# A change to a kernel

A Trainium2 kernel in Tile. Each change is traced through the code before it is run; then its result is given, and at the end why.

## The inputs

From the reference program:

~~~python
D_MODEL = 1024
BATCH = 1
SEQ = 512
DEPTH = 1
PLE_DIM = 256
RET_HEADS = 4
RET_QK_DIM = 256
RET_V_DIM = 512
RET_CHUNK = 128
MLA_HEADS = 8
MLA_NOPE_DIM = 128
MLA_ROPE_DIM = 64
MLA_QK_DIM = MLA_NOPE_DIM + MLA_ROPE_DIM
MLA_V_DIM = 128
MLA_Q_LORA = 384
MLA_KV_LORA = 256
ATTN_BLOCK = 128
D_FF = 4 * D_MODEL
ROPE_BASE = 10000.0
RMS_EPS = 1e-6
RET_QK_W = RET_HEADS * RET_QK_DIM
RET_V_W = RET_HEADS * RET_V_DIM
MLA_V_W = MLA_HEADS * MLA_V_DIM
IN_SIZES = (RET_QK_W, RET_QK_W, RET_V_W, RET_V_W, MLA_Q_LORA, MLA_KV_LORA, MLA_ROPE_DIM, D_MODEL, D_MODEL)
IN_WIDTH = sum(IN_SIZES)
kernel_name = "hybrid_retention_mla_gated_block"
_drawn_inputs = setup_inputs
def setup_inputs(seed: int = 0) -> dict:
    key = jax.random.key(seed)
    ks = jax.random.split(key, 24)
    def dense(k, shape, fan_in):
        return jax.random.normal(k, shape, jnp.float32) * (fan_in ** -0.5)
    def gain(k, n):
        return 1.0 + 0.05 * jax.random.normal(k, (DEPTH, n), jnp.float32)
    x = jax.random.normal(ks[0], (BATCH, SEQ, D_MODEL), jnp.float32)
    p = jax.random.normal(ks[1], (DEPTH, BATCH, SEQ, PLE_DIM), jnp.float32)
    offset = jax.random.randint(ks[2], (BATCH, 1), 0, 1024, dtype=jnp.int32)
    positions = offset + jnp.arange(SEQ, dtype=jnp.int32)[None, :]
    return {
        "x": x,
        "p": p,
        "positions": positions,
        "norm_mix": gain(ks[3], D_MODEL),
        "w_in": dense(ks[4], (DEPTH, D_MODEL, IN_WIDTH), D_MODEL),
        "ret_norm": gain(ks[5], RET_V_W),
        "q_lat_norm": gain(ks[6], MLA_Q_LORA),
        "kv_lat_norm": gain(ks[7], MLA_KV_LORA),
        "w_uq": dense(ks[8], (DEPTH, MLA_Q_LORA, MLA_HEADS * MLA_QK_DIM), MLA_Q_LORA),
        "w_ukv": dense(ks[9], (DEPTH, MLA_KV_LORA, MLA_HEADS * (MLA_NOPE_DIM + MLA_V_DIM)), MLA_KV_LORA),
        "q_norm": gain(ks[10], MLA_QK_DIM),
        "k_norm": gain(ks[11], MLA_QK_DIM),
        "w_br": dense(ks[12], (DEPTH, RET_V_W, D_MODEL), RET_V_W),
        "w_bm": dense(ks[13], (DEPTH, MLA_V_W, D_MODEL), MLA_V_W),
        "w_o": dense(ks[14], (DEPTH, D_MODEL, D_MODEL), D_MODEL),
        "norm_mlp": gain(ks[15], D_MODEL),
        "w_up": dense(ks[16], (DEPTH, D_MODEL, D_FF), D_MODEL),
        "w_down": dense(ks[17], (DEPTH, D_FF, D_MODEL), D_FF),
        "norm_ple": gain(ks[18], D_MODEL),
        "w_ple_gate": dense(ks[19], (DEPTH, D_MODEL, D_MODEL), D_MODEL),
        "w_ple": dense(ks[20], (DEPTH, PLE_DIM, D_MODEL), PLE_DIM),
    }
def setup_inputs(seed=0):
    import zlib
    import numpy as np
    out = dict(_drawn_inputs(seed))
    spreads = {}
    factors = {'ret_norm': 14.997,
     'q_lat_norm': 8.0,
     'kv_lat_norm': 8.0,
     'q_norm': 8.0,
     'k_norm': 8.0,
     'norm_ple': 61.116,
     'norm_mlp': 3.755}
    for name, (base, spread) in spreads.items():
        noise = np.random.default_rng([zlib.crc32(name.encode()), seed]).standard_normal(out[name].shape)
        drawn = base * np.exp(spread * noise) if base else spread * noise
        out[name] = __import__('jax').numpy.asarray(drawn.astype(out[name].dtype))
    for name, factor in factors.items():
        out[name] = (out[name] * factor).astype(out[name].dtype)
    return out
~~~

## The kernel

This version passes the check below.

~~~python
from contextlib import ExitStack
import numpy as np
import concourse.bass as bass
import concourse.tile as tile
from concourse import mybir
from concourse._compat import with_exitstack
F32 = mybir.dt.float32
F32R = mybir.dt.float32r
I32 = mybir.dt.int32
AF = mybir.ActivationFunctionType
ALU = mybir.AluOpType
AX = mybir.AxisListType
P = 128
S = 512
D = 1024
RH, RQK, RV = 4, 256, 512
MH, NOPE, ROPE, VD = 8, 128, 64, 128
QL, KVL = 384, 256
QKD = NOPE + ROPE
DFF = 4096
EPS = 1e-6
O_RQ, O_RK, O_RV, O_RG, O_CQ, O_CKV, O_KR, O_GR, O_GM = 0, 1024, 2048, 4096, 6144, 6528, 6784, 6848, 7872
G_MIX, G_RET, G_QL, G_KVL, G_QN, G_QA, G_QB, G_KN, G_KR, G_MLP, G_PLE, G_N = (
    0, 8, 24, 27, 29, 30, 31, 32, 33, 34, 42, 50)
C_ID, C_MASK, C_IND, C_INVR, C_INVM, C_SGN, C_N = 0, 128, 256, 260, 261, 262, 263
NDYN, NW, NRAW, AHEAD = 63, 3, 3, 1
def _tiles(w, rows, cols):
    m = w[rows][:, cols]
    nk = m.shape[0] // P
    return m.reshape(nk, P, m.shape[1]).transpose(1, 0, 2).reshape(P, nk * m.shape[1])
def _rng(a, n):
    return np.arange(a, a + n)
def chunk_specs():
    spec = {}
    def add(key, name, rows, cols):
        spec[key] = (len(rows) // P * len(cols), lambda w: _tiles(w[name], rows, cols))
    half = ROPE // 2
    cat = np.concatenate
    kr = cat([_rng(O_KR, half), _rng(O_KR + half, half), _rng(O_KR + half, half), _rng(O_KR, half)])
    first = cat([_rng(O_CKV, KVL), kr])
    full = _rng(0, D)
    for k in range(8):
        add(("a1", k), "w_in", _rng(k * P, P), first)
    for n in range(3):
        add(("cq", n), "w_in", full, _rng(O_CQ + n * P, P))
    for h in range(MH):
        spec["kq", h] = (2 * P + 3 * P, lambda w, h=h: cat([
            _tiles(w["w_ukv"], _rng(0, KVL), _rng(h * 256, P)), _tiles(w["w_uq"], _rng(0, QL), _rng(h * QKD, P))], axis=1))
    for p in range(4):
        add(("v", p), "w_ukv", _rng(0, KVL), cat([_rng(h * 256 + P, P) for h in (2 * p, 2 * p + 1)]))
    for gq in range(2):
        ac = cat([_rng((4 * gq + i) * QKD + NOPE, half) for i in range(4)])
        add(("qr", gq), "w_uq", _rng(0, QL), cat([ac, ac + half]))
    for n in range(8):
        add(("gr", n), "w_in", full, _rng(O_GR + n * P, P))
        for k in range(2):
            add(("gm", n, k), "w_in", _rng(k * S, S), _rng(O_GM + n * P, P))
        for key, name in (("bm", "w_bm"), ("o", "w_o"), ("pg", "w_ple_gate")):
            add((key, n), name, full, _rng(n * P, P))
    for h in range(RH):
        for key, o in (("rq", O_RQ), ("rk", O_RK)):
            for n in range(2):
                if h:
                    add((key, h, n), "w_in", full, _rng(o + h * RQK + n * P, P))
                else:
                    for k in range(2):
                        add((key, h, n, k), "w_in", _rng(k * S, S), _rng(o + h * RQK + n * P, P))
        for k in range(4):
            add(("rv", h, k), "w_in", _rng(2 * k * P, 2 * P), _rng(O_RV + h * RV, RV))
            add(("rg", h, k), "w_in", full, _rng(O_RG + h * RV + k * P, P))
            add(("br", h, k), "w_br", _rng(h * RV, RV), _rng(2 * k * P, 2 * P))
    for gg in range(2):
        for n in range(16):
            add(("up", gg, n), "w_up", full, _rng((16 * gg + n) * P, P))
        for n in range(8):
            for k in range(2):
                add(("dn", gg, n, k), "w_down", _rng((16 * gg + 8 * k) * P, D), _rng(n * P, P))
    for n in range(2):
        add(("ple", n), "w_ple", _rng(0, 256), _rng(4 * n * P, 4 * P))
    return spec
def constants():
    c = np.zeros((P, C_N), np.float32)
    c[:, C_ID:C_ID + P] = np.eye(P)
    c[:, C_MASK:C_MASK + P] = np.where(np.tril(np.ones((P, P))) > 0, 0.0, -1e30)
    for i in range(4):
        c[32 * i:32 * i + 32, C_IND + i] = 1.0
    c[:, C_INVR] = 10000.0 ** (-np.arange(128, dtype=np.float64) / 128)
    c[:, C_INVM] = np.tile(10000.0 ** (-np.arange(32, dtype=np.float64) / 32), 4)
    c[64:96, C_SGN] = -1.0
    c[96:128, C_SGN] = 1.0
    log_g = np.log1p(-np.exp2(-5.0 - np.arange(RH)))
    diff = (np.arange(640) - 128)[None, :] - np.arange(P)[:, None]
    dec = np.where(diff >= 0, np.exp(np.maximum(diff, 0)[None] * log_g[:, None, None]), 0.0) * RQK ** -0.5
    return c, dec.astype(np.float32)
@with_exitstack
def trunk_layer(ctx: ExitStack, tc: tile.TileContext, xT, pT, pos, gains, const, decay, wstream, outT):
    nc = tc.nc
    cpool = ctx.enter_context(tc.tile_pool(name="cpool", bufs=1))
    dyn = ctx.enter_context(tc.tile_pool(name="dyn", bufs=NDYN))
    wpool = ctx.enter_context(tc.tile_pool(name="wpool", bufs=NW))
    small = ctx.enter_context(tc.tile_pool(name="small", bufs=3))
    psum = ctx.enter_context(tc.tile_pool(name="psum", bufs=8, space=bass.MemoryType.PSUM))
    TT, STT, TS = nc.vector.tensor_tensor, nc.vector.scalar_tensor_tensor, nc.vector.tensor_scalar
    ACT = nc.scalar.activation
    def MM(*a, **k):
        return tc.keep_in_program_order(nc.tensor.matmul(*a, **k))
    def T(name, dtype=F32):
        return dyn.tile([P, S], dtype, tag="t", name=name)
    def B(name):
        return psum.tile([P, S], F32, tag="ps", name=name)
    def sm(name, m=4, keep=False):
        return small.tile([P, m], F32, tag=name if keep else f"s_{name}", name=name, bufs=1 if keep else 2)
    cst = cpool.tile([P, C_N], F32, tag="cst", name="cst")
    gn = cpool.tile([P, G_N], F32, tag="gn", name="gn")
    ones = cpool.tile([P, 32], F32, tag="ones", name="ones")
    maskr = cpool.tile([P, 3 * P], F32R, tag="maskr", name="maskr")
    identr = cpool.tile([P, P], F32R, tag="identr", name="identr")
    ath = cpool.tile([P, 1408], F32R, tag="ath", name="ath")
    atl = cpool.tile([P, 1408], F32R, tag="atl", name="atl")
    ident = cst[:, C_ID:C_ID + P]
    def g(col):
        return gn[:, col:col + 1]
    def at(j):
        o, n = ((640, 512), (256, 384), (1152, 256), (0, 256))[j]
        return ath[:, o:o + n], atl[:, o:o + n]
    spec = chunk_specs()
    offset, o = {}, 0
    for key, (width, _) in spec.items():
        offset[key] = o
        o += P * width
    steps, wt = [], {}
    def step(key, fn, *args):
        steps.append((key, fn, args))
    def load_chunk(key):
        width, o = spec[key][0], offset[key]
        nm = "_".join(str(x) for x in key)
        raw = wpool.tile([P, width], F32, tag="wraw", name="wr_" + nm, padded_shape=[P, 1024], bufs=NRAW)
        nc.sync.dma_start(raw, wstream[o:o + P * width].rearrange("(p c) -> p c", p=P))
        hi = wpool.tile([P, width], F32R, tag="whi", name="wh_" + nm, padded_shape=[P, 1024])
        lo = wpool.tile([P, width], F32R, tag="wlo", name="wl_" + nm, padded_shape=[P, 1024])
        ACT(hi, raw, AF.Copy)
        TT(lo, raw, hi.bitcast(F32), op=ALU.subtract)
        wt[key] = (hi, lo)
    def run_steps():
        order = list(dict.fromkeys(k for k, _, _ in steps if k is not None))
        assert set(order) == set(spec), set(order) ^ set(spec)
        rank = {k: i for i, k in enumerate(order)}
        loaded = len(wt)
        for key, fn, args in steps:
            if key is not None:
                while loaded < min(len(order), rank[key] + 1 + AHEAD):
                    load_chunk(order[loaded])
                    loaded += 1
                fn(wt[key], *args)
            else:
                fn(*args)
    def mm3(ps, stat, mov, first, last):
        (sh, sl), (mh, ml) = stat, mov
        MM(ps, sl, mh, start=first, stop=False)
        MM(ps, sh, ml, start=False, stop=False)
        MM(ps, sh, mh, start=False, stop=last)
    def cut(pair, a, n=P):
        return pair[0][:, a:a + n], pair[1][:, a:a + n]
    def split(src, name, scale=None, hi=None, lo=None):
        hi = T(name + "h", F32R) if hi is None else hi
        lo = T(name + "l", F32R) if lo is None else lo
        if scale is None:
            ACT(hi, src, AF.Copy)
            TT(lo, src, hi.bitcast(F32), op=ALU.subtract)
        else:
            ACT(hi, src, AF.Copy, scale=scale)
            STT(lo, src, scale, hi.bitcast(F32), op0=ALU.mult, op1=ALU.subtract)
        return hi, lo
    def proj(ps, acts, w, base=0, stride=P, k0=0, k1=None):
        n = len(acts)
        for k in range(k0, n if k1 is None else k1):
            mm3(ps, cut(w, base + (k - k0) * stride), acts[k], k == 0, k == n - 1)
        return ps
    def rsqrt(y, a, m):
        t = sm(f"nt{m}", m)
        TS(y.bitcast(I32), a.bitcast(I32), 1, None, op0=ALU.logical_shift_right)
        TS(y.bitcast(I32), y.bitcast(I32), -1, 0x5F3759DF, op0=ALU.mult, op1=ALU.add)
        for _ in range(3):
            TT(t, y, y, op=ALU.mult)
            STT(t, t, -0.5, a, op0=ALU.mult, op1=ALU.mult)
            STT(y, t, 1.5, y, op0=ALU.add, op1=ALU.mult)
    def stats(st, sq, rows=P, mov=None, first=True, last=True):
        mov = ones[0:rows, 0:1] if mov is None else mov
        for b in range(4):
            MM(st[:, b], sq[0:rows, b * P:b * P + P], mov, start=first and b == 0, stop=last and b == 3,
               skip_group_check=True)
    def blocks(ps, c):
        return ps[:, 0:4 * c].rearrange("p (b c) -> p b c", c=c)
    def bcast(ps, col):
        for b in range(4):
            MM(ps[:, b * P:b * P + P], col(b).to_broadcast((P, P)), ident, is_transpose=True, start=b == 0,
               stop=b == 3, skip_group_check=True)
        return ps
    V = {}
    nc.scalar.dma_start(gn, gains)
    posi = dyn.tile([P, S], I32, tag="t", name="posi")
    nc.gpsimd.dma_start(cst, const)
    nc.gpsimd.dma_start(posi, pos.partition_broadcast(P))
    xs, xg = [], []
    for k in range(8):
        t = T(f"x{k}")
        nc.sync.dma_start(t, xT[:, k])
        xs.append(t)
        if k < 3:
            load_chunk(("a1", k))
            xg.append(split(t, f"xg{k}", g(G_MIX + k)))
    nc.vector.memset(ones, 1.0)
    nc.vector.memset(ath[:, 0:P].bitcast(F32), 0.0)
    nc.vector.memset(atl[:, 0:P].bitcast(F32), 0.0)
    nc.vector.memset(maskr.bitcast(F32), 0.0)
    def first_products(w, k):
        if k == 0:
            V["pA"] = [B(f"pA{n}") for n in range(3)]
        if k >= 3:
            xg.append(split(xs[k], f"xg{k}", g(G_MIX + k)))
        for n in range(3):
            mm3(V["pA"][n], cut(w, n * P), xg[k], k == 0, k == 7)
        ACT(xs[k], xs[k], AF.Square)
        if k:
            TT(xs[0], xs[0], xs[k], op=ALU.add)
    def latent_kv():
        V["ckv"] = [split(V["pA"][n], f"ckv{n}", g(G_KVL + n)) for n in range(2)]
        sq = [T(f"sqkv{n}") for n in range(2)]
        for n in range(2):
            ACT(sq[n], V["pA"][n], AF.Square)
        sqk, kz = T("sqkr"), T("kz")
        ACT(sqk[0:ROPE], V["pA"][2][0:ROPE], AF.Square)
        ACT(kz, V["pA"][2], AF.Copy, scale=g(G_KR))
        TT(sq[0], sq[0], sq[1], op=ALU.add)
        V.update(sqkv=sq[0], sqkr=sqk, kz=kz)
    def latent_q(w, n):
        ps = proj(B(f"pcq{n}"), xg, w)
        V.setdefault("cq", []).append(split(ps, f"cq{n}", g(G_QL + n)))
        sq = T(f"sqcq{n}")
        ACT(sq, ps, AF.Square)
        if n:
            TT(V["sqcq"], V["sqcq"], sq, op=ALU.add)
        else:
            V["sqcq"] = sq
    def mean_rsqrt(name, st, n):
        a, r = sm(name + "a"), sm(name, keep=True)
        TS(a, st.rearrange("p b c -> p (b c)"), 1.0 / n, EPS, op0=ALU.mult, op1=ALU.add)
        rsqrt(r, a, 4)
        return r, a
    def x_stats():
        st = blocks(B("stx"), 1)
        stats(st, xs[0])
        V["rx"], _ = mean_rsqrt("rx", st, D)
        V["rx2"] = sm("rx2", keep=True)
        TT(V["rx2"], V["rx"], V["rx"], op=ALU.mult)
    def kv_stats():
        rx, rx2 = V["rx"], V["rx2"]
        pr = bcast(B("prx"), lambda b: rx[:, b:b + 1])
        V["rbc"] = T("rbc")
        ACT(V["rbc"], pr, AF.Copy)
        ps = B("stkv")
        st = blocks(ps, 2)
        stats(st[:, :, 0:1], V["sqkv"], last=False)
        stats(st[:, :, 1:2], V["sqkr"], ROPE, first=False)
        akv, rkv, rho = sm("akv"), sm("rkv"), sm("rho", keep=True)
        TT(akv, st[:, :, 0], rx2, op=ALU.mult)
        TS(akv, akv, 1.0 / KVL, EPS, op0=ALU.mult, op1=ALU.add)
        rsqrt(rkv, akv, 4)
        TT(rho, akv, rkv, op=ALU.mult)
        TT(rkv, rkv, rx, op=ALU.mult)
        V["f2"], V["f1"] = (sm(n, 16, keep=True).rearrange("p (b c) -> p b c", c=4) for n in ("f2", "f1"))
        V["skr"] = sm("skr", keep=True)
        for i in range(2):
            TT(V["f2"][:, :, i], rkv, rkv, op=ALU.mult)
            nc.vector.tensor_copy(V["f1"][:, :, i], rkv)
        TT(V["skr"], st[:, :, 1], rx2, op=ALU.mult)
        V["rho"] = rho
    def q_stats():
        st = blocks(B("stcq"), 1)
        stats(st, V["sqcq"])
        acq, rcq = sm("acq"), sm("rcq")
        TT(acq, st[:, :, 0], V["rx2"], op=ALU.mult)
        TS(acq, acq, 1.0 / QL, EPS, op0=ALU.mult, op1=ALU.add)
        rsqrt(rcq, acq, 4)
        TT(rcq, rcq, V["rx"], op=ALU.mult)
        for i in (2, 3):
            TT(V["f2"][:, :, i], rcq, rcq, op=ALU.mult)
            TS(V["f1"][:, :, i], rcq, QKD ** -0.5, None, op0=ALU.mult)
    def trig(name, posf, inv):
        ang, kf, c_, s_ = T(name + "a"), T(name + "k"), T(name + "c"), T(name + "s")
        TS(ang, posf, inv, None, op0=ALU.mult)
        TS(kf, ang, 1.0 / (2 * np.pi), 12582912.0, op0=ALU.mult, op1=ALU.add)
        TS(kf, kf, 12582912.0, None, op0=ALU.subtract)
        rest = 2 * np.pi
        for bits in (7, 7, 7, 0):
            e = np.floor(np.log2(rest))
            part = float(np.float32(rest))
            if bits:
                part = float(np.floor(rest / 2.0 ** (e - bits + 1)) * 2.0 ** (e - bits + 1))
            STT(ang, kf, -part, ang, op0=ALU.mult, op1=ALU.add)
            rest -= part
        TS(ang, ang, 3.1415925, -3.1415925, op0=ALU.min, op1=ALU.max)
        return ang, c_, s_
    def mask_parts():
        ACT(maskr[:, P:2 * P], cst[:, C_MASK:C_MASK + P], AF.Copy)
        ACT(identr, ident, AF.Copy)
    def sincos(ang, c_, s_):
        tc.keep_in_program_order(ACT(s_, ang, AF.Sin))
        tc.keep_in_program_order(ACT(c_, ang, AF.Sin, scale=0.5))
        ACT(c_, c_, AF.Square)
        TS(c_, c_, -2.0, 1.0, op0=ALU.mult, op1=ALU.add)
        return c_, s_
    def angles():
        posf = T("posf")
        nc.vector.tensor_copy(posf, posi)
        V["posf"] = posf
        V["am"] = trig("tm", posf, cst[:, C_INVM:C_INVM + 1])
    def tables():
        V["cm"], V["sn"] = sincos(*V["am"])
    def ret_angles():
        V["ar"] = trig("tr", V["posf"], cst[:, C_INVR:C_INVR + 1])
    def ret_sincos():
        V["cr"], V["sr"] = sincos(*V["ar"])
    def ret_tables():
        for key in ("cr", "sr"):
            TT(V[key], V[key], V["rbc"], op=ALU.mult)
    def rotary_key():
        prh = bcast(B("prho"), lambda b: V["rho"][:, b:b + 1])
        t1, t2, kr, kz = T("t1"), T("t2"), T("krot"), V["kz"]
        TT(t1[0:64], kz[0:64], V["cm"][0:64], op=ALU.mult)
        STT(t2[0:64], kz[64:128], cst[64:128, C_SGN:C_SGN + 1], V["sn"][64:128], op0=ALU.mult, op1=ALU.mult)
        TT(t1[0:64], t1[0:64], t2[0:64], op=ALU.add)
        TT(kr[0:64], t1[0:64], prh[0:64], op=ALU.mult)
        TT(kr[64:128], t1[0:64], prh[0:64], op=ALU.mult)
        V["kp"] = split(kr, "kp")
    H = [dict() for _ in range(MH)]
    zm, mo = [None] * 8, [None] * MH
    def kq_head(w, h):
        for key, acts, base, gain in (("k", V["ckv"], 0, G_KN), ("q", V["cq"], 2 * P, G_QN)):
            ps = proj(B(f"p{key}{h}"), acts, w, base)
            H[h][key] = split(ps, f"{key}{h}", g(gain))
            H[h]["sq" + key] = T(f"sq{key}{h}")
            ACT(H[h]["sq" + key], ps, AF.Square)
    def value_pair(w, p):
        v = []
        for bb in range(2):
            ps = B(f"pv{p}{bb}")
            hi, lo = T(f"v{p}{bb}h", F32R), T(f"v{p}{bb}l", F32R)
            for i in range(2):
                b = 2 * bb + i
                for k in range(2):
                    c = slice(i * 256, i * 256 + 256)
                    mm3(ps[:, c], cut(V["ckv"][k], b * P), cut(w, k * 256, 256), k == 0, k == 1)
            for i in range(2):
                b = 2 * bb + i
                c = slice(i * 256, i * 256 + 256)
                v.append(split(ps[:, c], None, V["f1"][:, b, 0:1], hi=hi[:, c], lo=lo[:, c]))
        H[2 * p]["v"] = [cut(x, 0) for x in v]
        H[2 * p + 1]["v"] = [cut(x, P) for x in v]
    def query_rotary(w, gq):
        cm, sn = V["cm"], V["sn"]
        pa = proj(B(f"pqa{gq}"), V["cq"], w, 0, 2 * P)
        pb = proj(B(f"pqb{gq}"), V["cq"], w, P, 2 * P)
        sa, sb = T(f"sa{gq}"), T(f"sb{gq}")
        ACT(sa, pa, AF.Square)
        ACT(sb, pb, AF.Square)
        o1, o2, t1, t2 = T(f"o1{gq}"), T(f"o2{gq}"), T(f"qt1{gq}"), T(f"qt2{gq}")
        STT(o1, pa, g(G_QA), cm, op0=ALU.mult, op1=ALU.mult)
        STT(t2, pa, g(G_QA), sn, op0=ALU.mult, op1=ALU.mult)
        STT(t1, pb, g(G_QB), sn, op0=ALU.mult, op1=ALU.mult)
        STT(o2, pb, g(G_QB), cm, op0=ALU.mult, op1=ALU.mult)
        TT(o1, o1, t1, op=ALU.subtract)
        TT(o2, o2, t2, op=ALU.add)
        TT(sa, sa, sb, op=ALU.add)
        h1, l1 = split(o1, f"qr1{gq}")
        h2, l2 = split(o2, f"qr2{gq}")
        for i in range(4):
            t = dyn.tile([P, S], F32R, tag="qp", name=f"qp{gq}{i}", bufs=6)
            for j, srct in enumerate((h1, h2, l1, l2)):
                nc.sync.dma_start(t[32 * j:32 * j + 32].bitcast(F32), srct[32 * i:32 * i + 32].bitcast(F32))
            H[4 * gq + i]["qp"] = t
        V["sa"] = sa
    def rotary_stats(gq):
        st = blocks(B(f"sqr{gq}"), 4)
        stats(st, V["sa"], mov=cst[:, C_IND:C_IND + 4])
        for i in range(2):
            ad = sm(f"ad{i}", 16).rearrange("p (b c) -> p b c", c=4)
            for c in range(2):
                nc.vector.tensor_copy(ad[:, :, c], V["skr"])
            TT(ad[:, :, 2:4], st[:, :, 2 * i:2 * i + 2], V["f2"][:, :, 2:4], op=ALU.mult)
            V["ad", 2 * gq + i] = ad
    def pair_sums(p):
        ps = B(f"sums{p}")
        for i, (h, key) in enumerate(((2 * p, "sqk"), (2 * p + 1, "sqk"), (2 * p, "sqq"), (2 * p + 1, "sqq"))):
            MM(ps[32 * i:32 * i + 32], ones, H[h][key], start=True, stop=True, tile_position=(0, 32 * i),
               skip_group_check=True)
        V["sums", p] = T(f"sums{p}")
        ACT(V["sums", p], ps, AF.Copy)
    def pair_stats(p):
        sums, ps = V["sums", p], B(f"st{p}")
        for b in range(4):
            MM(ps[:, b * P:b * P + P], sums[:, b * P:b * P + P], ident, is_transpose=True, start=b == 0, stop=b == 3,
               skip_group_check=True)
        st = ps.rearrange("p (b c r) -> p b c r", b=4, r=32)[:, :, :, 0]
        a, r, nsc = sm("ha", 16), sm("hr", 16), sm("nsc", 8)
        ab, rb = (t.rearrange("p (b c) -> p b c", c=4) for t in (a, r))
        nb = nsc.rearrange("p (b c) -> p b c", c=2)
        TT(ab, st, V["f2"], op=ALU.mult)
        TT(ab, ab, V["ad", p], op=ALU.add)
        TS(a, a, 1.0 / QKD, EPS, op0=ALU.mult, op1=ALU.add)
        rsqrt(r, a, 16)
        TT(rb, rb, V["f1"], op=ALU.mult)
        TS(nb, rb[:, :, 2:4], -1.0, None, op0=ALU.mult)
        for i in range(2):
            H[2 * p + i].update(rk=rb[:, :, i:i + 1], rq=rb[:, :, 2 + i:3 + i], nsc=nb[:, :, i])
    def head_factor(h):
        d = H[h]
        pb = bcast(B(f"pbk{h}"), lambda b: d["rk"][:, b])
        d["kf"] = T(f"kf{h}")
        ACT(d["kf"], pb, AF.Copy)
    def scores(h):
        d = H[h]
        (qh, ql), (kh, kl), (kph, kpl), qp = d["q"], d["k"], V["kp"], d["qp"]
        pr = wpool.tile([P, 1280], F32, tag="prob", name=f"p{h}", bufs=2)
        mx, ng, sums, rs = sm("mx"), sm("ng"), sm("sums"), sm("rs")
        cols = []
        for b in range(4):
            N, used = max(256, (b + 1) * P), (b + 1) * P
            bs = slice(b * P, b * P + P)
            ps = B(f"sc{h}{b}")
            MM(ps[:, 0:N], ql[:, bs], kh[:, 0:N], start=True, stop=False)
            MM(ps[:, 0:N], qh[:, bs], kl[:, 0:N], start=False, stop=False)
            MM(ps[:, 0:N], qp[:, bs], kpl[:, 0:N], start=False, stop=False)
            MM(ps[:, 0:N], qp[:, bs], kph[:, 0:N], start=False, stop=False)
            MM(ps[:, 0:N], qh[:, bs], kh[:, 0:N], start=False, stop=False)
            if b:
                MM(ps[:, N - 256:N], identr, maskr[:, 0:256], start=False, stop=True)
            else:
                MM(ps[:, 0:256], identr, maskr[:, P:P + 256], start=False, stop=True)
            o = b * (b + 1) // 2 * P
            p = pr[:, o:o + used]
            nc.vector.tensor_tensor_reduce(out=p, in0=ps[:, 0:used], in1=d["kf"][:, 0:used], scale=1.0, scalar=-3e38,
                                           op0=ALU.mult, op1=ALU.max, accum_out=mx[:, b:b + 1])
            cols.append(p)
        for b0, b1 in ((0, 2), (2, 4)):
            TT(ng[:, b0:b1], mx[:, b0:b1], d["nsc"][:, b0:b1], op=ALU.mult)
            for b in range(b0, b1):
                ACT(cols[b], cols[b], AF.Exp, bias=ng[:, b:b + 1], scale=d["rq"][:, b], accum_out=sums[:, b:b + 1])
            nc.vector.reciprocal(rs[:, b0:b1], sums[:, b0:b1])
            for b in range(b0, b1):
                TS(cols[b], cols[b], rs[:, b:b + 1], None, op0=ALU.mult)
        d["p"] = cols
    def transposes(h):
        pr = H[h]["p"]
        for nm, js, dst in (("a", (3, 1), 128), ("b", (0,), 640), ("c", (2,), 1152)):
            ps = B(f"pt{h}{nm}")
            o = 0
            for j in js:
                for b in range(j, 4):
                    MM(ps[:, o:o + P], pr[b][:, j * P:j * P + P], ident, is_transpose=True, start=o == 0,
                       stop=j == js[-1] and b == 3, skip_group_check=True)
                    o += P
            split(ps[:, 0:o], None, hi=ath[:, dst:dst + o], lo=atl[:, dst:dst + o])
    def attend(h):
        ps = B(f"mo{h}")
        for j in range(4):
            N = max(256, (4 - j) * P)
            mm3(ps[:, S - N:S], H[h]["v"][j], at(j), j == 0, j == 3)
        mo[h] = T(f"mo{h}")
        ACT(mo[h], ps, AF.Copy)
    gate_ps = {}
    def gate_m(w, n, half):
        if half == 0:
            gate_ps[n] = B(f"gm{n}")
        proj(gate_ps[n], xg, w, k0=4 * half, k1=4 * half + 4)
        if half == 1:
            zm[n] = T(f"zm{n}")
            TT(zm[n], gate_ps[n], V["rbc"], op=ALU.mult)
    def mo_split(h):
        mo[h] = split(mo[h], f"mos{h}")
    def branch_m(w, n):
        ps = proj(B(f"bm{n}"), mo, w)
        tc.keep_in_program_order(ACT(zm[n], zm[n], AF.Sigmoid))
        TT(zm[n], zm[n], ps, op=ALU.mult)
    ret, sgr, mixed = [None] * 8, [None] * 8, [None] * 8
    R = [dict(rog=[None] * 4, og=[]) for _ in range(RH)]
    def ret_qk(w, h, key, n, half=None):
        d = R[h]
        if half is None:
            ps = proj(B(f"{key}{h}{n}"), xg, w)
        else:
            if half == 0:
                d["half"] = B(f"{key}{h}{n}")
            ps = proj(d["half"], xg, w, k0=4 * half, k1=4 * half + 4)
            if half == 0:
                return
        a, b = T(f"{key}a{h}{n}"), T(f"{key}b{h}{n}")
        TT(a, ps, V["cr"] if n == 0 else V["sr"], op=ALU.mult)
        TT(b, ps, V["sr"] if n == 0 else V["cr"], op=ALU.mult)
        if n == 0:
            d[key] = (a, b)
        else:
            a0, b0 = d[key]
            TT(a0, a0, a, op=ALU.subtract)
            TT(b0, b0, b, op=ALU.add)
            d[key] = (split(a0, f"{key}x{h}"), split(b0, f"{key}y{h}"))
    def ret_v(w, h, kk):
        d = R[h]
        if kk == 0:
            d["pv"] = [B(f"rv{h}{b}") for b in range(4)]
        for k in range(2):
            for b in range(4):
                mm3(d["pv"][b], cut(xg[2 * kk + k], b * P), cut(w, k * 512, 512), kk + k == 0, kk == 3 and k == 1)
        if kk == 3:
            d["v"] = [split(d["pv"][b], f"rv{h}{b}", V["rx"][:, b:b + 1]) for b in range(4)]
    def ret_scores(h):
        d = R[h]
        dec = cpool.tile([P, 640], F32, tag="dec", name=f"dec{h}")
        tc.keep_in_program_order(nc.sync.dma_start(dec, decay[h]))
        for j in range(4):
            N = max(256, (4 - j) * P)
            ps = B(f"rs{h}{j}")
            for c in range(2):
                mm3(ps[:, 0:N], cut(d["rk"][c], j * P), cut(d["rq"][c], S - N, N), c == 0, c == 1)
            s32 = T(f"s{h}{j}")
            d0 = P + S - N - j * P
            TT(s32[:, 0:N], ps[:, 0:N], dec[:, d0:d0 + N], op=ALU.mult)
            split(s32[:, 0:N], None, hi=at(j)[0], lo=at(j)[1])
    def ret_attend(h):
        d = R[h]
        for m in range(4):
            ps = B(f"ro{h}{m}")
            for j in range(4):
                N = max(256, (4 - j) * P)
                mm3(ps[:, S - N:S], cut(d["v"][j], m * P), at(j), j == 0, j == 3)
            t, sq = T(f"og{h}{m}"), T(f"sqo{h}{m}")
            ACT(t, ps, AF.Copy, scale=g(G_RET + 4 * h + m))
            d["og"].append(t)
            ACT(sq, ps, AF.Square)
            if m:
                TT(d["sq"], d["sq"], sq, op=ALU.add)
            else:
                d["sq"] = sq
    def ret_stats(h):
        st = blocks(B(f"so{h}"), 1)
        stats(st, R[h]["sq"])
        R[h]["r"], _ = mean_rsqrt(f"ro{h}", st, RV)
    def ret_factor(h):
        r = R[h]["r"]
        R[h]["bc"] = bcast(B(f"pbo{h}"), lambda b: r[:, b:b + 1])
        for m in range(4):
            TT(R[h]["og"][m], R[h]["og"][m], R[h]["bc"], op=ALU.mult)
    def ret_gate(w, h, m):
        ps = proj(B(f"rg{h}{m}"), xg, w)
        z, sg = T(f"z{h}{m}"), T(f"sg{h}{m}")
        TT(z, ps, V["rbc"], op=ALU.mult)
        tc.keep_in_program_order(ACT(sg, z, AF.Sigmoid))
        TT(z, z, sg, op=ALU.mult)
        R[h]["rog"][m] = z
    def ret_gated(h):
        d = R[h]
        for m in range(4):
            TT(d["og"][m], d["og"][m], d["rog"][m], op=ALU.mult)
            d["rog"][m] = split(d["og"][m], f"rog{h}{m}")
    def branch_r(w, h, half):
        for i in range(2):
            n = 2 * half + i
            ps = proj(B(f"br{h}{n}"), R[h]["rog"], w, i * P, 2 * P)
            if h == 0:
                ret[n] = T(f"ret{n}")
                ACT(ret[n], ps, AF.Copy)
            else:
                TT(ret[n], ret[n], ps, op=ALU.add)
    def gate_r(w, n):
        ps = proj(B(f"gr{n}"), xg, w)
        sgr[n] = T(f"gr{n}")
        TT(sgr[n], ps, V["rbc"], op=ALU.mult)
        ACT(sgr[n], sgr[n], AF.Sigmoid)
    def mix(n):
        TT(ret[n], ret[n], sgr[n], op=ALU.mult)
        TT(ret[n], ret[n], zm[n], op=ALU.add)
        mixed[n] = split(ret[n], f"mix{n}")
    x2, x2g, x3g, pw = [], [], [], []
    f = [[], []]
    def square_sum(key, t, name):
        sq = T(name)
        ACT(sq, t, AF.Square)
        if key in V:
            TT(V[key], V[key], sq, op=ALU.add)
        else:
            V[key] = sq
    def out_proj(w, n):
        t = T(f"xr{n}")
        nc.sync.dma_start(t, xT[:, n])
        ps = proj(B(f"wo{n}"), mixed, w)
        TT(t, t, ps, op=ALU.add)
        x2.append(t)
        x2g.append(split(t, f"x2g{n}", g(G_MLP + n)))
        square_sum("sq2", t, f"sq2{n}")
    def token_stats(name, key):
        st = blocks(B("st" + name), 1)
        stats(st, V[key])
        V["r" + name], _ = mean_rsqrt("r" + name, st, D)
    def token_factor(name):
        pb = bcast(B("pb" + name), lambda b: V["r" + name][:, b:b + 1])
        V["bc" + name] = T("bc" + name)
        ACT(V["bc" + name], pb, AF.Copy)
    up_ps = {}
    def up(w, gg, n):
        up_ps[gg, n] = proj(B(f"up{gg}{n}"), x2g, w)
    def up_out(gg, n):
        u = T(f"u{gg}{n}")
        STT(u, up_ps[gg, n], 0.0, V["bcx2"], op0=ALU.max, op1=ALU.mult)
        ACT(u, u, AF.Square)
        f[gg].append(split(u, f"f{gg}{n}"))
    def down(w, gg, n, k2):
        if k2 == 0:
            V["dn"] = B(f"dn{gg}{n}")
        ps = V["dn"]
        for k in range(8):
            mm3(ps, cut(w, k * P), f[gg][8 * k2 + k], k2 + k == 0, k2 == 1 and k == 7)
        if k2 == 1:
            TT(x2[n], x2[n], ps, op=ALU.add)
            if gg == 1:
                x3g.append(split(x2[n], f"x3g{n}", g(G_PLE + n)))
                square_sum("sq3", x2[n], f"sq3{n}")
    def ple_in():
        V["pp"] = []
        for k in range(2):
            t = T(f"p{k}")
            nc.sync.dma_start(t, pT[:, k])
            V["pp"].append(split(t, f"pp{k}"))
    def ple(w, half):
        for i in range(4):
            ps = proj(B(f"pw{half}{i}"), V["pp"], w, i * P, 4 * P)
            t = T(f"pw{half}{i}")
            ACT(t, ps, AF.Copy)
            pw.append(t)
    pg_ps = {}
    def ple_gate(w, n, cuts=1):
        N = S // cuts
        pg_ps[n] = []
        for c in range(cuts):
            ps = B(f"pg{n}{c}")
            for k in range(8):
                mm3(ps[:, 0:N], cut(w, k * P), cut(x3g[k], c * N, N), k == 0, k == 7)
            pg_ps[n].append(ps[:, 0:N])
    def ple_out(n):
        N = S // len(pg_ps[n])
        z = T(f"zg{n}")
        for c, ps in enumerate(pg_ps[n]):
            cs = slice(c * N, c * N + N)
            TT(z[:, cs], ps, V["bcx3"][:, cs], op=ALU.mult)
            ACT(z[:, cs], z[:, cs], AF.Sigmoid)
            TT(z[:, cs], z[:, cs], pw[n][:, cs], op=ALU.mult)
            TT(z[:, cs], z[:, cs], x2[n][:, cs], op=ALU.add)
            nc.sync.dma_start(outT[n * P:n * P + P, cs], z[:, cs])
    fillers = [(("gm", n, half), gate_m, n, half) for n in range(8) for half in range(2)]
    fillers.append((None, ret_tables))
    fillers += [((key, 0, n, half), ret_qk, 0, key, n, half) for key in ("rq", "rk") for n in range(2) for half in range(2)]
    def fill(n=1):
        for _ in range(n):
            if fillers and fillers[0][0] is None:
                step(*fillers.pop(0))
            if fillers:
                step(*fillers.pop(0))
    for k in range(8):
        step(("a1", k), first_products, k)
    step(None, latent_kv)
    step(("cq", 0), latent_q, 0)
    step(None, x_stats)
    step(None, angles)
    step(("cq", 1), latent_q, 1)
    step(None, kv_stats)
    step(None, tables)
    step(("cq", 2), latent_q, 2)
    fill(2)
    step(None, rotary_key)
    step(None, q_stats)
    step(("v", 0), value_pair, 0)
    step(("qr", 0), query_rotary, 0)
    step(("kq", 0), kq_head, 0)
    step(None, mask_parts)
    step(("kq", 1), kq_head, 1)
    step(None, rotary_stats, 0)
    fill(1)
    step(None, pair_sums, 0)
    step(None, ret_angles)
    fill(1)
    step(None, pair_stats, 0)
    step(None, ret_sincos)
    fill(2)
    step(None, head_factor, 0)
    step(None, head_factor, 1)
    for h in range(MH):
        p, more = h // 2, h + 2 < MH
        step(None, scores, h)
        if h % 2 == 0:
            if more:
                step(("kq", h + 2), kq_head, h + 2)
            else:
                fill(2)
            if h:
                step(None, attend, h - 1)
            if more:
                step(("kq", h + 3), kq_head, h + 3)
            else:
                fill(1)
            if h == 2:
                step(("qr", 1), query_rotary, 1)
            step(None, transposes, h)
            if h == 2:
                step(None, rotary_stats, 1)
            fill(1)
        else:
            if more:
                step(None, pair_sums, p + 1)
                step(("v", p + 1), value_pair, p + 1)
                step(None, pair_stats, p + 1)
            else:
                fill(1)
            step(None, attend, h - 1)
            fill(1)
            step(None, transposes, h)
            if more:
                step(None, head_factor, h + 1)
                step(None, head_factor, h + 2)
            fill(1)
        for i in range(3 if h >= 6 else 0):
            step(None, mo_split, 3 * (h - 6) + i)
    fill(1)
    step(None, attend, MH - 1)
    step(None, mo_split, MH - 2)
    fill(len(fillers))
    step(None, mo_split, MH - 1)
    for n in range(8):
        step(("bm", n), branch_m, n)
    for h in range(RH):
        for key in ("rq", "rk"):
            for n in range(2 if h else 0):
                step((key, h, n), ret_qk, h, key, n)
        for k in range(4):
            step(("rv", h, k), ret_v, h, k)
        step(None, ret_scores, h)
        gates = [(("rg", h, m), ret_gate, h, m) for m in range(4)]
        if h == 0:
            for _ in range(2):
                step(*gates.pop(0))
        else:
            for k in range(4):
                step(("br", h - 1, k), branch_r, h - 1, k)
        step(None, ret_attend, h)
        step(*gates.pop(0))
        step(None, ret_stats, h)
        step(*gates.pop(0))
        step(None, ret_factor, h)
        for gt in gates:
            step(*gt)
        step(None, ret_gated, h)
    for n in range(3):
        step(("gr", n), gate_r, n)
    for k in range(4):
        step(("br", RH - 1, k), branch_r, RH - 1, k)
        step(None, mix, 2 * k)
        for n in (2 * k + 3, 2 * k + 4):
            if n < 8:
                step(("gr", n), gate_r, n)
        step(None, mix, 2 * k + 1)
    for n in range(8):
        step(("o", n), out_proj, n)
    for gg in range(2):
        for n in range(16):
            step(("up", gg, n), up, gg, n)
            if (gg, n) == (0, 0):
                step(None, token_stats, "x2", "sq2")
            elif (gg, n) == (0, 1):
                step(None, token_factor, "x2")
                step(None, up_out, 0, 0)
                step(None, up_out, 0, 1)
            else:
                step(None, up_out, gg, n)
        if gg == 1:
            step(None, ple_in)
        for n in range(8):
            for k in range(2):
                step(("dn", gg, n, k), down, gg, n, k)
    step(("ple", 0), ple, 0)
    step(("pg", 0), ple_gate, 0)
    step(None, token_stats, "x3", "sq3")
    step(("ple", 1), ple, 1)
    step(None, token_factor, "x3")
    step(None, ple_out, 0)
    for n in range(1, 8):
        step(("pg", n), ple_gate, n, 2 if n == 7 else 1)
        step(None, ple_out, n)
    run_steps()
def _host(inputs):
    x = np.asarray(inputs["x"])[0]
    w = {k: np.asarray(inputs[k])[0] for k in ("w_in", "w_uq", "w_ukv", "w_br", "w_bm", "w_o", "w_up", "w_down", "w_ple_gate", "w_ple")}
    v = {k: np.asarray(inputs[k])[0] for k in ("norm_mix", "ret_norm", "q_lat_norm", "kv_lat_norm", "q_norm", "k_norm", "norm_mlp", "norm_ple")}
    def cols(a):
        return np.ascontiguousarray(a.reshape(-1, P).T)
    qa, qb = v["q_norm"][128:160], v["q_norm"][160:192]
    ka, kb = v["k_norm"][128:160], v["k_norm"][160:192]
    gains = np.concatenate([
        cols(v["norm_mix"]), cols(v["ret_norm"]), cols(v["q_lat_norm"]), cols(v["kv_lat_norm"]),
        v["q_norm"][:128, None], np.tile(qa, 4)[:, None], np.tile(qb, 4)[:, None],
        v["k_norm"][:128, None], np.concatenate([ka, kb, kb, ka])[:, None],
        cols(v["norm_mlp"]), cols(v["norm_ple"])], axis=1)
    const, dec = constants()
    stream = np.concatenate([fn(w).reshape(-1) for _, fn in chunk_specs().values()])
    return {
        "xT": np.ascontiguousarray(x.T.reshape(8, P, S).transpose(1, 0, 2)),
        "pT": np.ascontiguousarray(np.asarray(inputs["p"])[0, 0].T.reshape(2, P, S).transpose(1, 0, 2)),
        "pos": np.ascontiguousarray(np.asarray(inputs["positions"])[0]),
        "gains": np.ascontiguousarray(gains),
        "const": const,
        "decay": dec,
        "wstream": stream,
    }
def kernel(**inputs):
    import concourse.bacc as _bacc
    from concourse.bass_utils import run_bass_kernel_spmd as _run
    arrays = _host(inputs)
    nc = _bacc.Bacc("TRN2", target_bir_lowering=False, num_devices=1)
    args = [nc.dram_tensor(n, a.shape, mybir.dt.from_np(a.dtype), kind="ExternalInput").ap() for n, a in arrays.items()]
    args.append(nc.dram_tensor("outT", (D, S), F32, kind="ExternalOutput").ap())
    with tile.TileContext(nc) as tc:
        trunk_layer(tc, *args)
    r = _run(nc, [arrays], core_ids=[0])
    return np.ascontiguousarray(r.results[0]["outT"].T)[None]
~~~

## The check

Each version is built for the chip and then run in the instruction-level simulator with its race detector on. The run must end, and the outputs must be finite and agree with the reference within bounds. A version can fail by a data race, a semaphore race, a deadlock, NaN or inf, wrong values, a read of memory that it has not written, or a refusal by the build. The simulator fills memory that was never written with NaN and refuses most reads of bytes that still belong to an earlier tile. Tile gives a tile its slot at its first write; tiles of one tag take their slots in the order in which the code first writes them, while other ready work may be reordered; a deadlock over slots is found when the kernel is built.

## Change 1, to the kernel above

~~~diff
--- before.py
+++ after.py
@@ -23,7 +23,7 @@
 G_MIX, G_RET, G_QL, G_KVL, G_QN, G_QA, G_QB, G_KN, G_KR, G_MLP, G_PLE, G_N = (
     0, 8, 24, 27, 29, 30, 31, 32, 33, 34, 42, 50)
 C_ID, C_MASK, C_IND, C_INVR, C_INVM, C_SGN, C_N = 0, 128, 256, 260, 261, 262, 263
-NDYN, NW, NRAW, AHEAD = 63, 3, 3, 1
+NDYN, NW, NRAW, AHEAD, EARLY = 55, 5, 2, 1, 1
 def _tiles(w, rows, cols):
     m = w[rows][:, cols]
     nk = m.shape[0] // P
@@ -52,9 +52,12 @@
         ac = cat([_rng((4 * gq + i) * QKD + NOPE, half) for i in range(4)])
         add(("qr", gq), "w_uq", _rng(0, QL), cat([ac, ac + half]))
     for n in range(8):
-        add(("gr", n), "w_in", full, _rng(O_GR + n * P, P))
         for k in range(2):
             add(("gm", n, k), "w_in", _rng(k * S, S), _rng(O_GM + n * P, P))
+            if n < EARLY:
+                add(("gr", n, k), "w_in", _rng(k * S, S), _rng(O_GR + n * P, P))
+        if n >= EARLY:
+            add(("gr", n), "w_in", full, _rng(O_GR + n * P, P))
         for key, name in (("bm", "w_bm"), ("o", "w_o"), ("pg", "w_ple_gate")):
             add((key, n), name, full, _rng(n * P, P))
     for h in range(RH):
@@ -571,12 +574,22 @@
                 ACT(ret[n], ps, AF.Copy)
             else:
                 TT(ret[n], ret[n], ps, op=ALU.add)
-    def gate_r(w, n):
-        ps = proj(B(f"gr{n}"), xg, w)
+    def gate_r(w, n, half=None):
+        if half is None:
+            ps = proj(B(f"gr{n}"), xg, w)
+        else:
+            if half == 0:
+                gate_ps["r", n] = B(f"gr{n}")
+            ps = proj(gate_ps["r", n], xg, w, k0=4 * half, k1=4 * half + 4)
+            if half == 0:
+                return
         sgr[n] = T(f"gr{n}")
         TT(sgr[n], ps, V["rbc"], op=ALU.mult)
-        ACT(sgr[n], sgr[n], AF.Sigmoid)
+        if half is None:
+            ACT(sgr[n], sgr[n], AF.Sigmoid)
     def mix(n):
+        if n < EARLY:
+            ACT(sgr[n], sgr[n], AF.Sigmoid)
         TT(ret[n], ret[n], sgr[n], op=ALU.mult)
         TT(ret[n], ret[n], zm[n], op=ALU.add)
         mixed[n] = split(ret[n], f"mix{n}")
@@ -658,6 +671,7 @@
     fillers = [(("gm", n, half), gate_m, n, half) for n in range(8) for half in range(2)]
     fillers.append((None, ret_tables))
     fillers += [((key, 0, n, half), ret_qk, 0, key, n, half) for key in ("rq", "rk") for n in range(2) for half in range(2)]
+    fillers += [(("gr", n, half), gate_r, n, half) for n in range(EARLY) for half in range(2)]
     def fill(n=1):
         for _ in range(n):
             if fillers and fillers[0][0] is None:
@@ -683,13 +697,13 @@
     step(None, mask_parts)
     step(("kq", 1), kq_head, 1)
     step(None, rotary_stats, 0)
-    fill(1)
+    fill(2)
     step(None, pair_sums, 0)
     step(None, ret_angles)
     fill(1)
     step(None, pair_stats, 0)
     step(None, ret_sincos)
-    fill(2)
+    fill(3)
     step(None, head_factor, 0)
     step(None, head_factor, 1)
     for h in range(MH):
@@ -709,9 +723,9 @@
             if h == 2:
                 step(("qr", 1), query_rotary, 1)
             step(None, transposes, h)
+            fill(1)
             if h == 2:
                 step(None, rotary_stats, 1)
-            fill(1)
         else:
             if more:
                 step(None, pair_sums, p + 1)
@@ -757,12 +771,12 @@
         for gt in gates:
             step(*gt)
         step(None, ret_gated, h)
-    for n in range(3):
+    for n in range(EARLY, EARLY + 2):
         step(("gr", n), gate_r, n)
     for k in range(4):
         step(("br", RH - 1, k), branch_r, RH - 1, k)
         step(None, mix, 2 * k)
-        for n in (2 * k + 3, 2 * k + 4):
+        for n in (EARLY + 2 * k + 2, EARLY + 2 * k + 3):
             if n < 8:
                 step(("gr", n), gate_r, n)
         step(None, mix, 2 * k + 1)
~~~

### Trace

1. The diff, in order.
 - Constants: tag "t" of `dyn` goes from 63 to 55 slots, `whi`/`wlo` from 3 to 5, `wraw` from 3 to 2; `EARLY` = 1.
 - `chunk_specs`: ("gr",0) becomes ("gr",0,0) and ("gr",0,1), 512 columns each.
 - `gate_r`: optional halves, with a PSUM tile kept in `gate_ps["r", n]`; the sigmoid of the halved case moves to `mix`.
 - `fillers`: two gr halves at the end.
 - `fill` counts: 1 to 2 after `rotary_stats` 0, 2 to 3 after `ret_sincos`; in even heads the fill now precedes `rotary_stats(1)`.
 - Tail: `gate_r` steps start at n = 1.

2. Chunk keys. Are all used once? Fillers use ("gr",0,0) and ("gr",0,1); the tail gives 1, 2, then 3,4 / 5,6 / 7. The set equals `spec`, so the assert holds. `fill(len(fillers))` drains the list.

3. Halved `gate_r`. Half 0 runs k = 0..3 with `start` at k = 0; half 1 runs k = 4..7 with `stop` at k = 7. Weights are cut at `(k - k0) * stride`, at most 384+128 = 512. `sgr[0]` is written by the TT in half 1 and passed through the sigmoid in `mix(0)` before its multiply. Values are unchanged.

4. Space per partition. `dyn` loses 8 × 2 KiB, `whi`/`wlo` gain 2 × 8 KiB, `wraw` loses 4 KiB: a net fall of 4 KiB. Two raw slots suffice, since each raw tile is read only by its own ACT and TT.

5. Fill schedule. gm0 after `latent_q` 2; gm1 after `rotary_stats` 0; gm2 half 0; then gm2 half 1 and gm3; gm4 half 0 in head 0; gm4 half 1 and gm5 half 0 in head 1; gm5 half 1 in head 2. So zm0..zm4 exist before head 2. `ret_tables` falls in head 5, after `ret_sincos`.

6. Do 55 slots of "t" suffice? Live at the start of head 0: xg 16, ckv 4, rbc 1, cm/sn 2, cq 6, kp 2, v of pair 0 4, k/q of heads 0 and 1 8, cr/sr 2, zm 4, kf 2 = 51. `scores(0)` ends k0, q0, kf0: 46. `kq_head(2)` adds 6 (52); `kq_head(3)` adds 6 (58). Does the fourth tile of `kq_head(3)` hang? Its matmuls write PSUM only, so the PE goes on to `transposes(0)`, gm4 half 0 and `scores(1)`, which frees five. This excess resolves: 53 after `scores(1)`.

7. Head 1. sums1 makes 54 and releases four squares (50), v of pair 1 gives 54, `pair_stats` frees sums (53), mo0 54, zm4 55. kf2 finds no slot. The banks then held are pbk2, pbk3, gm5 and four of `scores(2)`: seven of eight. The matmuls of `scores(2)` do not read kf2, and they are the last readers of k2 and q2, so four slots come free. kf2 and kf3 fit; after `scores(2)` the count is 52.

8. Head 2, first part. `kq_head(4)` writes kh, kl, sqk (55); q4h waits. `attend(1)` follows on the PE and is the last reader of v of pair 0; its matmuls need no new "t" tile, so four slots return. q4h, q4l, sqq4 and mo1 then go in: 52 + 6 − 4 + 1 = 55.

9. Next comes `kq_head(5)`. Live: xg 16, ckv 4, rbc 1, cm/sn 2, cq 6, kp 2, v of pair 1 4, k/q of head 3 4, kf3 1, head 4 6, cr/sr 2, zm 5, mo0 and mo1 2. The sum is 55. k5h waits for a release. Which remaining readers can run?
 - Matmuls are wrapped in `tc.keep_in_program_order`, so the PE proceeds pk5, pq5, pqa1, pqb1, `transposes(2)`, gm5 half 1. Held banks are gm5, pk5, pq5, pqa1, pqb1, with three for the transposes, which drain to `ath`/`atl` without "t".
 - None of these is the last reader of anything: cq and ckv are needed by `kq_head(6)`, xg by later gates.
 - The next PE instruction is `stats(st, V["sa"], ...)` of `rotary_stats(1)`. `sa` is first written by `ACT(sa, pa, AF.Square)`, after the six tiles of `kq_head(5)` in tag order, so it has no slot. The PE stops there.
 - `scores(3)`, which would free k3, q3 and kf3, and `attend(2)`/`attend(3)`, which would free v of pair 1, are behind that matmul. zm5's TT would need a later "t" tile. cm/sn end only with `query_rotary(1)`. mo0/mo1 end with `mo_split` after `scores(6)`, and that allocates first.

10. Is the margin sensitive to a miscount? To let the PE pass, `sa` must exist: seven more tiles on 55, so 62 slots. The earlier code had one zm fewer (54), so 61 of 63 sufficed; then `rotary_stats(1)` and `scores(3)` ran and released slots, and `sb` ended with `TT(sa, sa, sb)`. That agrees with the passing constant. Here the shortage is seven slots, which no single-tile error would cover.

11. Other places. The `qp` tag holds one old tile plus four at `query_rotary(1)`, under 6. gr0's bank is held only across `attend(7)`. Sigmoid on ScalarE from SBUF is legal; the Trainium skill lists Sigmoid among its functions. None of these adds a fault.

12. Weighing. Step 9 gives a cycle: k5h waits for a slot, the slots wait for `scores(3)` or later, `scores(3)` waits in PE order for the `sa` statistics, and `sa` waits in tag order behind k5h. It follows from tag order and the kept matmul order on every schedule, so the forecast is a slot deadlock, found at the build.

Verdict before the run: it deadlocks (chance of passing: 6 in 100).

### Result

The version deadlocked.

~~~text
DeadlockException: Deadlock detected!
Tile k5h_1430 (needed by I-1432, InstActivation from kernel.py::174) is waiting for a slot of tag 't' of pool 'dyn' (bufs=55); all of that tag's slots are held by ckv0h_277, ckv0l_278, ckv1h_281, ckv1l_282, cq0h_325, cq0l_326, cq1h_398, cq1l_399, cq2h_483, cq2l_484, k3h_1046, k3l_1047, k4h_1380, k4l_1381, kf3_1297, kph_542, kpl_543, mo0_1244, mo1_1415, q3h_1062, q3l_1063, q4h_1396, q4l_1397, rbc_410, sqk4_1384, sqq4_1400, tmc_357, tms_358, trc_818, trs_819, v10h_1169, v10l_1170, v11h_1188, v11l_1189, xg0h_89, xg0l_90, xg1h_101, xg1l_102, xg2h_113, xg2l_114, xg3h_178, xg3l_179, xg4h_199, xg4l_2 [cut]
Tile wh_gm_7_0_1886 (needed by I-1888, InstActivation from kernel.py::144) is waiting for a slot of tag 'whi' of pool 'wpool' (bufs=5); all of that tag's slots are held by wh_gm_6_0_1631, wh_gm_6_1_1715, wh_kq_6_1767, wh_kq_7_1836, wh_v_2_1542.
Tile wr_gm_7_1_2013 (needed by I-2014, InstDMACopy from kernel.py::141) is waiting for a slot of tag 'wraw' of pool 'wpool' (bufs=2); all of that tag's slots are held by wr_gm_7_0_1884, wr_v_3_1938.
If the tiles on a line above must be live at the same time, raise bufs= for their tag or give some of them another tag.
  line 842, in kernel: with tile.TileContext(nc) as tc:
~~~

## Trying a fix

Step 9 found this: k5h_1430 waits in tag 't' with bufs=55, behind k3, q3, kf3 and v10/v11; the cut list likely ends in zm tiles. Six head-5 tiles plus sa and sb make 63; running query_rotary(1) first, with 61 slots, avoids holding both.

~~~diff
--- before.py
+++ after.py
@@ -24,5 +24,5 @@
     0, 8, 24, 27, 29, 30, 31, 32, 33, 34, 42, 50)
 C_ID, C_MASK, C_IND, C_INVR, C_INVM, C_SGN, C_N = 0, 128, 256, 260, 261, 262, 263
-NDYN, NW, NRAW, AHEAD, EARLY = 55, 5, 2, 1, 1
+NDYN, NW, NRAW, AHEAD, EARLY = 61, 4, 2, 1, 1
 def _tiles(w, rows, cols):
     m = w[rows][:, cols]
@@ -717,10 +717,10 @@
             if h:
                 step(None, attend, h - 1)
+            if h == 2:
+                step(("qr", 1), query_rotary, 1)
             if more:
                 step(("kq", h + 3), kq_head, h + 3)
             else:
                 fill(1)
-            if h == 2:
-                step(("qr", 1), query_rotary, 1)
             step(None, transposes, h)
             fill(1)
~~~

Rotary work peaks near 60 and frees tmc and tms before head 5 takes six slots. The tight place is ret_scores(2): xg 16, rbc, cr/sr 2, zm 8, sgr0, ret 8, rog 8, rq/rk 8, v 8 make 60, plus one s32, exactly 61; 55 would have failed there too. Space matches the passing kernel: 122 + 32 + 8 against 126 + 36 KiB. A miscount by one is the risk. Chance of passing: 80 in 100.

The patched version passed the check.

The pass confirms the two hunks together, not either alone, and the patched version was not run on a chip. By count they cure the wait and need each other. "55 would have failed there too" is false: the matmuls of `ret_scores(2)` fill four free banks without an `s32` and release rq/rk. The patch gives up one of the five `whi`/`wlo` slots, returns six of the eight slots taken from tag "t", and moves `query_rotary(1)` ahead of `kq_head(5)`; `NDYN` = 63 would need more space.

## Why change 1 failed

The rule comes from the code and the stated tag order: a matmul kept by `tc.keep_in_program_order` can run only when its operand exists, and a tile gets a slot only after the earlier first writes of its tag.

The statistics matmul reads `sa` after `TT(sa, sa, sb)`, so the old order needs 55 + 6 + 2 = 63 slots.

Before the change the same order stood with four `zm`, 54 tiles, so 62 of 63 slots sufficed.

On a chip. The build stops while the instructions are being ordered, so no program exists and nothing reaches a chip.

The trace in hindsight. Step 9 decided it.

Step 10 is false. "seven more tiles on 55, so 62 slots" omits `sb`: the matmul reads `sa` after `TT(sa, sa, sb)`, so eight tiles and 63 slots are needed. For the same reason "61 of 63 sufficed" should be 62, and "the shortage is seven slots" should be eight.

The first result settles that the waits of steps 6 to 8 do resolve, since the build came as far as k5h.

To carry over. When a change cuts a shared tag's slots or moves work earlier, count the live tiles at the tightest point. Add every tile, in first-write order, that must exist before the next kept-order matmul can run, including partners such as `sb` that feed its operand.
